# A change to a kernel

A Trainium2 kernel in Tile. Each change is traced through the code before it is run; then its result is given, and at the end why.

## The inputs

From the reference program:

~~~python
D_MODEL = 1024
BATCH = 1
SEQ = 128
DEPTH = 2
DEC_BATCH = 1
DEC_SEQ = 1024
PAST_LEN = 128
GRID_W = 64
N_EVEN = (DEPTH + 1) // 2
N_ODD = DEPTH // 2
HEAD_DIM = 64
ATTN_WIDTH = D_MODEL // 2
N_Q_HEADS = ATTN_WIDTH // HEAD_DIM
N_KV_HEADS = N_Q_HEADS // 4
Q_PER_KV = N_Q_HEADS // N_KV_HEADS
KV_WIDTH = N_KV_HEADS * HEAD_DIM
CONV_WIDTH = D_MODEL - ATTN_WIDTH
WINDOW = 128
BLOCK = 128
ROPE_BASE = 10000.0
ROPE_FREQS = HEAD_DIM // 4
ATTN_SCALE = HEAD_DIM ** -0.5
NEG = -1e30
POOL_WIDTH = D_MODEL
POOL_SIZES = (2, 4, 8, 16)
N_POOL_GROUPS = len(POOL_SIZES)
POOL_GROUP = POOL_WIDTH // N_POOL_GROUPS
EPS = 1e-6
EVEN_SIZES = (CONV_WIDTH, CONV_WIDTH, CONV_WIDTH, CONV_WIDTH, ATTN_WIDTH, KV_WIDTH, KV_WIDTH, ATTN_WIDTH)
EVEN_IN = sum(EVEN_SIZES)
EVEN_SPLITS = tuple(int(s) for s in np.cumsum(EVEN_SIZES)[:-1])
ODD_IN = 2 * POOL_WIDTH
kernel_name = "hybrid_diffusion_prefix_conv_swa_pool_step"
_first_inputs = setup_inputs
_narrow_inputs = setup_inputs
~~~

The reference program's inputs, by name, type and shape:

~~~text
x_prompt: float32 [1, 128, 1024]
x_sample: float32 [1, 1024, 1024]
cache_k: float32 [1, 1, 128, 2, 64]
cache_v: float32 [1, 1, 128, 2, 64]
c: float32 [1, 1024]
c_ctx: float32 [1024]
ada_w_e: float32 [1, 1024, 3072]
ada_b_e: float32 [1, 3072]
norm_g_e: float32 [1, 1024]
w_in_e: float32 [1, 1024, 3328]
conv_w: float32 [1, 3, 512]
conv_b: float32 [1, 512]
q_norm_g: float32 [1, 64]
k_norm_g: float32 [1, 64]
sink: float32 [1, 8]
w_out_e: float32 [1, 1024, 1024]
ada_w_o: float32 [1, 1024, 3072]
ada_b_o: float32 [1, 3072]
norm_g_o: float32 [1, 1024]
w_in_o: float32 [1, 1024, 2048]
pool_w: float32 [1, 4, 256, 256]
pool_scale: float32 [1, 1024]
w_out_o: float32 [1, 1024, 1024]
~~~

## The kernel

This version passes the check below. Parts that the changes do not touch are left out, as marked.

~~~python
from contextlib import ExitStack
import numpy as np
import concourse.bass as bass
import concourse.tile as tile
from concourse import mybir
from concourse._compat import with_exitstack
F32 = mybir.dt.float32
F32R = mybir.dt.float32r
AF = mybir.ActivationFunctionType
ALU = mybir.AluOpType
AX = mybir.AxisListType
PSUM = bass.MemoryType.PSUM
DRAM = bass.MemoryType.DRAM
P = 128
D = 1024
KT = D // P
NT = 9
CH = 384
NCH = 3
TOK = NT * P
NB = 8
EPS = 1e-6
NEG = -1e30
R_BE, R_GE, R_BO, R_GO, R_CW, R_CB, R_PS, R_END = 0, 24, 32, 56, 64, 76, 80, 88
U0, U1, UW = 8, 152, 1184
def f32(ap):
    return ap.bitcast(F32)
class Clock:
    def __init__(self):
        self.t, self.q, self.every = 0, {}, []
    def later(self, k, fn):
        self.q.setdefault(self.t + k, []).append(fn)
    def at(self, t, fn):
        self.q.setdefault(t, []).append(fn)
    def tick(self):
        self.t += 1
        for fn in self.q.pop(self.t, ()):
            fn()
        for fn in self.every:
            fn(self.t)
    def drain(self):
        while self.q:
            self.tick()
@with_exitstack
def trunk(ctx, tc, i, o):
    nc = tc.nc
    ctx.enter_context(tc.manual_schedule())
    S = ctx.enter_context(tc.tile_pool(name="S", bufs=1))
    ps = ctx.enter_context(tc.tile_pool(name="ps", bufs=1, space=PSUM))
    dram = ctx.enter_context(tc.tile_pool(name="dram", bufs=1, space=DRAM))
    V, A, T, G, Q = nc.vector, nc.scalar, nc.tensor, nc.gpsimd, nc.sync
    ck = Clock()
    later, tick = ck.later, ck.tick
    def acc(n=512):
        return ps.tile([P, n], F32, tag="acc", bufs=2, name="acc")
    def ptr(shape, dt=F32):
        return ps.tile(shape, dt, tag="tr", bufs=3, name="tr")
    def psc(n=512):
        return ps.tile([P, n], F32, tag="sc", bufs=2, name="sc")
    def po():
        return ps.tile([P, 512], F32, tag="o", bufs=1, name="po")
    def tt():
        return S.tile([P, 1024], F32, tag="t", bufs=2, name="t")
    def raw():
        return S.tile([P, 1024], F32, tag="raw", bufs=2, name="raw")
    def half_tile():
        return S.tile([P, 512], F32, tag="sg", bufs=2, name="sg")
    def wide():
        return S.tile([P, TOK], F32, tag="wide", bufs=1, name="wide")
    def split(hi, lo, src, eng=V):
        A.copy(hi, src)
        eng.tensor_tensor(out=lo, in0=src, in1=f32(hi), op=ALU.subtract)
    ident = S.tile([P, P], F32, name="ident")
    identr = S.tile([P, P], F32R, name="identr")
    ones2 = S.tile([P, 2], F32, name="ones2")
    onesr = S.tile([P, 2], F32R, name="onesr")
    mask = S.tile([P, 768], F32, name="mask")
    Lp = tc.tile_pool(name="L0", bufs=1, side="left")
    L = Lp.__enter__()
    crow = L.tile([16, P], F32, name="crow")
    colT = S.tile([P, R_END], F32, name="colT")
    bp1 = L.tile([P, 8], F32, name="bp1")
    gains = S.tile([P, 2, 64], F32, name="gains")
    sinkb = S.tile([P, 8], F32, name="sinkb")
    nsink = S.tile([P, 8], F32, name="nsink")
    epsc = S.tile([P, 1], F32, name="epsc")
    sc2 = S.tile([P, 2, KT], F32, name="sc2")
    c4 = L.tile([P, KT, 4], F32R, name="c4")
    c4f = L.tile([P, KT, 4], F32, name="c4f")
    ss = S.tile([P, 16], F32, name="ss")
    rstd = S.tile([P, 16], F32, name="rstd")
    sh_e = L.tile([P, KT, 2], F32, name="sh_e")
    s1_e = L.tile([P, KT, 2], F32, name="s1_e")
    sh_o = S.tile([P, KT, 2], F32, name="sh_o")
    s1_o = S.tile([P, KT, 2], F32, name="s1_o")
# ... lines 96 to 98 left out
    def load_rows(dst, r0, src):
        Q.dma_start(out=dst[r0:r0 + src.shape[0], :], in_=src)
    def vec(name):
        return i[name].rearrange("a (k p) -> (a k) p", p=P)
# ... lines 103 to 106 left out
    def x_rows(src_p, src_s, t):
        return src_p if t == 0 else src_s[(t - 1) * P:t * P, :]
    def rsqrt(r, sq, scale, n, eng=G):
        m = S.tile([P, 10], F32, tag="nm_", bufs=2, name="nm_")[:, :n]
        eng.tensor_scalar(out=m, in0=sq, scalar1=scale, scalar2=EPS, op0=ALU.mult, op1=ALU.add)
        A.activation(r, sq, AF.Sqrt, scale=scale, bias=epsc)
        V.reciprocal(out=r, in_=r)
        eng.tensor_tensor(out=m, in0=m, in1=r, op=ALU.mult)
        eng.tensor_tensor(out=m, in0=m, in1=r, op=ALU.mult)
        eng.tensor_scalar(out=m, in0=m, scalar1=-0.5, scalar2=1.5, op0=ALU.mult, op1=ALU.add)
        eng.tensor_tensor(out=r, in0=r, in1=m, op=ALU.mult)
    def preload(fn):
        A.activation(ss[:, 15:16], epsc, fn)
    class Stream:
        def __init__(self, srcs, eng=G):
            self.eng = eng
            self.srcs, self.n_f, self.n_s, self.raws, self.w = srcs, 0, 0, {}, {}
            self.limit = len(srcs)
        def fetch(self, upto):
            while self.n_f < min(upto, self.limit):
                r = raw()
                src = self.srcs[self.n_f]
                v = r.rearrange("p (a b) -> p a b", a=src.shape[1])
                Q.dma_start(out=v, in_=src)
                self.raws[self.n_f] = v
                self.n_f += 1
        def split(self, upto, pieces=1, home=None, eng=None, rest=None):
            while self.n_s < min(upto, self.limit):
# ... lines 135 to 137 left out
                wh = pool.tile(list(r.shape), F32R, tag=th, bufs=bufs, name="wh")
                wl = pool.tile(list(r.shape), F32R, tag=tl, bufs=bufs, name="wl")
# ... lines 140 to 150 left out
        def start(self, k):
            self.split(k + 1)
            return self.w.pop(k)
    def wsrc(w, c0, n=P):
        return w[:, c0:c0 + n].rearrange("(k p) c -> p k c", p=P)
    def mm3(p, kt, lh, ll, rh, rl, first, last):
        T.matmul(p, lh, rh, start=first, stop=False)
        T.matmul(p, lh, rl, start=False, stop=False)
        T.matmul(p, ll, rh, start=False, stop=last)
    def zchunk(w, c, hh, hl, done):
        wh, wl = w
        p = acc(CH)
        sl = slice(c * CH, (c + 1) * CH)
        for kt in range(KT):
            mm3(p, kt, wh[:, kt, :], wl[:, kt, :], hh[:, kt, sl], hl[:, kt, sl], kt == 0, kt == KT - 1)
            if kt == KT - 1:
                later(2, lambda: done(c, p))
            if kt % 2 == 1:
                tick()
    def ztile(st, job, hh, hl, done, chunks=range(NCH)):
        w = st.start(job)
        later(3, lambda: st.split(job + 2))
        for c in chunks:
            zchunk(w, c, hh, hl, done)
    win = i["w_in_e"][0]
    C_BG, C_CG, C_XS, C_GA, C_Q, C_GB = 0, 512, 1024, 1536, 2048, 2816
# ... lines 177 to 180 left out
    X0 = S.tile([P, 4, 1024], F32, tag="y", bufs=2, name="X0")
    X1 = S.tile([P, 4, 1024], F32, tag="y", bufs=2, name="X1")
# ... lines 183 to 185 left out
    ar = [S.tile([P, 4, 2 * D], F32, tag=tag, bufs=1, name="ar") for tag in ("hh", "hl")]
    araw = {kt: ar[kt // 4][:, kt % 4] for kt in range(KT)}
    def ada_load(kt):
        for c0, n in ((0, 2 * D),) if kt < KT - 1 else ((0, D), (D, D)):
            Q.dma_start(out=araw[kt][:, c0:c0 + n], in_=wae[kt * P:(kt + 1) * P, c0:c0 + n])
    def x_load(c):
        for t in range(3 * c, 3 * c + 3):
            Q.dma_start(out=xt[t], in_=x_rows(xp_dram, xs_dram, t))
    small = [(R_BE, vec("ada_b_e")), (R_GE, vec("norm_g_e")), (R_BO, vec("ada_b_o")), (R_GO, vec("norm_g_o")),
             (R_CW, i["conv_w"].rearrange("a w (k p) -> (a w k) p", p=P)), (R_CB, vec("conv_b")), (R_PS, vec("pool_scale"))]
    rows = []
    def small_load():
        r0, src = small[len(rows)]
        n = src.shape[0]
        rows.append((r0, n, L.tile([n, P], F32, name=f"rows{len(rows)}")))
        Q.dma_start(out=rows[-1][2], in_=src)
    CS = (1, 2, 0)
    x_load(CS[0])
# ... lines 204 to 220 left out
    def small_cols():
        pr = po()
        for r0, n, r in rows:
            T.transpose(pr[:, r0:r0 + n], r, ident[:n, :n])
        V.tensor_copy(colT, pr[:, :R_END])
        V.tensor_scalar(out=bp1, in0=colT[:, R_BE + 8:R_BE + 16], scalar1=1.0, scalar2=None, op0=ALU.add)
    junk = tt()
    junk2 = L.tile([P, D], F32, name="junk2")
    def square(t, eng=A):
        if eng is A:
            A.activation(junk, xt[t], AF.Square, accum_out=ss[:, t:t + 1])
        else:
            V.tensor_tensor_reduce(out=junk2, in0=xt[t], in1=xt[t], op0=ALU.mult, op1=ALU.add, scale=1.0, scalar=0.0, accum_out=ss[:, t:t + 1])
    def inv_rms(c, eng=G):
        t0 = 3 * c
        rsqrt(rstd[:, t0:t0 + 3], ss[:, t0:t0 + 3], 1.0 / D, 3, eng)
    def normed(t, act=False):
        if act:
            A.activation(xt[t], xt[t], AF.Copy, scale=rstd[:, t:t + 1])
        else:
            V.tensor_scalar(out=xt[t], in0=xt[t], scalar1=rstd[:, t:t + 1], scalar2=0.0, op0=ALU.mult, op1=ALU.add)
    ah, al = {}, {}
    def whole(kt, k):
        return k == 0 and kt in (0, 3, KT - 2, KT - 1)
    def ada_split(kt):
        r = araw[kt]
        for k in range(2):
            if whole(kt, k):
                continue
            h_, l_ = (L.tile([P, D], F32R, tag=tag, bufs=3, name=tag) for tag in ("ah", "al"))
            n = D if kt < KT - 1 else 512
            for a in range(0, D, n):
                split(h_[:, a:a + n], l_[:, a:a + n], r[:, k * D + a:k * D + a + n], V)
            ah[kt, k], al[kt, k] = h_, l_
    pa = [acc(), acc(), psc(), psc()]
    def ada_mm(kt, ks=(0, 1)):
        for k in ks:
            if whole(kt, k):
                for c in range(2):
                    T.matmul(pa[c][:4, :], c4f[:, kt, :], araw[kt][:, c * 512:(c + 1) * 512], start=(kt == 0), stop=(kt == KT - 1))
                continue
            parts = [ah.pop((kt, k)), al.pop((kt, k))]
            jobs = [(c, n) for n in range(2) for c in range(2)] if kt < KT - 1 else [(c, n) for c in range(2) for n in range(2)]
            for c, n in jobs:
                T.matmul(pa[2 * k + c][:4, :], c4[:, kt, :], parts[n][:, c * 512:(c + 1) * 512],
                         start=(kt == 0 and n == 0), stop=(kt == KT - 1 and n == 1))
    def ada_cols():
        r = L.tile([4, 2 * D], F32, name="row")
        bc = lambda ap: ap.unsqueeze(2).to_broadcast([P, KT, 2])
        pp = {1: po(), 0: ptr([P, 512])}
        def copies(k):
            for c in (2 * k, 2 * k + 1):
                dst = r[:, c * 512:(c + 1) * 512]
                if c % 2:
                    V.tensor_copy(dst, pa[c][:4, :])
                else:
                    A.copy(dst, pa[c][:4, :])
        def turn(k):
            for n in range(KT):
                T.transpose(pp[k][:, 4 * n:4 * n + 4], r[:, k * D + n * P:k * D + (n + 1) * P], ident[:4, :4])
        def total(k):
            m = pp[k][:, 64:64 + 2 * KT].rearrange("p (k c) -> p k c", c=2)
            V.reduce_sum(m, pp[k][:, :4 * KT].rearrange("p (k h c) -> p k c h", h=2, c=2), axis=AX.X)
            return m
        copies(0)
        turn(0)
        st_e.split(1, 2, home=(L, "ah", "al", 3))
        copies(1)
        turn(1)
        st_e.split(2, 2, rest=w1_low)
        w1_low[0](G)
        square(3 * CS[1])
        m = total(1)
        V.tensor_tensor(out=m, in0=m, in1=bc(bp1), op=ALU.add)
        V.tensor_tensor(out=s1_e, in0=m, in1=bc(colT[:, R_GE:R_GE + 8]), op=ALU.mult)
        m = total(0)
        V.tensor_tensor(out=sh_e, in0=m, in1=bc(colT[:, R_BE:R_BE + 8]), op=ALU.add)
    xps = {}
    def x_T(c, kt):
        p = ptr([P, 3, P])
        for k in range(3):
            T.transpose(p[:, k, :], xt[3 * c + k][:, kt * P:(kt + 1) * P], ident)
        xps[c, kt] = p.rearrange("p a b -> p (a b)")
    xT0 = L.tile([P, KT, CH], F32, name="xT0")
    def keep(kt):
        p = xps.pop((CS[0], kt))
        if kt % 4 == 3:
            V.tensor_copy(xT0[:, kt, :], p)
        else:
            A.copy(xT0[:, kt, :], p)
    hts = {}
    def on_v(c, kt):
        return (kt + (c == CS[0])) % 2 == 1
    def modulate(c, kt):
        p = xT0[:, kt, :] if c == CS[0] else xps.pop((c, kt))
        ht = hts[c, kt] = L.tile([P, CH], F32, tag="ht", bufs=3, name="ht")
        for lo, hi, cond in (((0, P, 0), (P, CH, 1)) if c == 0 else ((0, CH, 1),)):
            s_, b_ = s1_e[:, kt, cond:cond + 1], sh_e[:, kt, cond:cond + 1]
            if on_v(c, kt):
                V.tensor_scalar(out=ht[:, lo:hi], in0=p[:, lo:hi], scalar1=s_, scalar2=b_, op0=ALU.mult, op1=ALU.add)
            else:
                A.activation(ht[:, lo:hi], p[:, lo:hi], AF.Identity, scale=s_, bias=b_)
    def h_split(c, kt):
        cs = slice(c * CH, (c + 1) * CH)
        split(hh[:, kt, cs], hl[:, kt, cs], hts.pop((c, kt)), V if c == CS[0] or (c == CS[1] and 3 <= kt <= 5) else G)
    t0 = 3 * CS[0]
    square(t0)
    square(t0 + 1, V)
    square(t0 + 2)
    inv_rms(CS[0], V)
    for t in range(3):
        normed(t0 + t, t == 1)
    ada_split(0)
    def x_cols(ks):
        for k in ks:
            x_T(CS[0], k)
            keep(k)
    for kt in range(KT):
        if kt + 1 < KT:
            ada_split(kt + 1)
        if kt < KT - 2:
            ada_mm(kt)
        elif kt == KT - 2:
            ada_mm(kt, (0,))
            ada_mm(kt + 1, (0,))
            ada_mm(kt, (1,))
        else:
            ada_mm(kt, (1,))
        if kt < 4:
            x_cols((2 * kt, 2 * kt + 1))
        if kt == KT - 3:
            small_cols()
    hh = S.tile([P, KT, TOK], F32R, tag="hh", bufs=1, name="hh")
    hl = S.tile([P, KT, TOK], F32R, tag="hl", bufs=1, name="hl")
    order_0 = [(c, kt) for c in CS for kt in range(KT)]
    w1_low = []
    ada_cols()
    w01 = [st_e.start(0)]
    a0 = {}
    def first_done(c):
        if c == CS[0]:
            cv["p"] = wide()
        p = cv["p"][:, cs_(c)]
        A.copy(p, a0[c][0])
        V.tensor_tensor(out=p, in0=a0[c][1], in1=p, op=ALU.mult)
        if c == CS[2]:
            conv_pieces(0)
    def first_tiles():
        modulate(*order_0[0])
        h_split(*order_0[0])
        modulate(*order_0[1])
        w1_low[1](V)
        w01.append(st_e.start(1))
        a, b = 3 * CS[1], 3 * CS[2]
        extra = {0: [lambda: square(a + 1, V)], 1: [lambda: square(a + 2)], 2: [lambda: inv_rms(CS[1], V)],
                 3: [lambda: normed(a), lambda: normed(a + 1)], 4: [lambda: normed(a + 2)],
                 5: [lambda: square(b)], 7: [lambda: square(b + 1)], 9: [lambda: square(b + 2, V)], 10: [lambda: inv_rms(CS[2], V)],
                 11: [lambda: normed(b), lambda: normed(b + 1)], 12: [lambda: normed(b + 2)], 17: [lambda: st_e.split(3, eng=V)]}
        for n, (c, kt) in enumerate(order_0):
            if kt == 0:
                get = acc if c == CS[1] else psc
                a0[c] = [get(CH), get(CH)]
            sl = slice(c * CH, (c + 1) * CH)
            for z, (wh, wl) in zip(a0[c], w01):
                T.matmul(z, wh[:, kt, :], hh[:, kt, sl], start=kt == 0, stop=False)
                T.matmul(z, wl[:, kt, :], hh[:, kt, sl], start=False, stop=False)
            for z, (wh, wl) in zip(a0[c], w01):
                T.matmul(z, wh[:, kt, :], hl[:, kt, sl], start=False, stop=kt == KT - 1)
            if kt == KT - 1:
                later(2, lambda c=c: first_done(c))
            if n + 3 < len(order_0) and order_0[n + 3][0] != CS[0]:
                x_T(*order_0[n + 3])
            work = [lambda: h_split(*order_0[n + 1])] if n + 1 < len(order_0) else []
            if n + 2 < len(order_0):
                work.insert(0 if on_v(*order_0[n + 2]) else 1, lambda: modulate(*order_0[n + 2]))
            for f in work:
                f()
            for f in extra.get(n, ()):
                f()
            tick()
    cv = {}
    def cs_(c):
        return slice(c * CH, (c + 1) * CH)
    def conv_cg(j, c, z):
        if c == 0:
            cv["p"] = wide()
        A.copy(cv["p"][:, cs_(c)], z)
    def conv_piece(j, c):
        p, y = cv["p"], yc[:, j, :]
        w0_, w1_, w2_ = (colT[:, R_CW + 4 * k + j:R_CW + 4 * k + j + 1] for k in range(3))
        lo, hi = c * CH, (c + 1) * CH
        d = y[:, lo:hi] if j == 0 else half_tile()[:, :CH]
        A.activation(d, p[:, lo:hi], AF.Identity, scale=w1_, bias=colT[:, R_CB + j:R_CB + j + 1])
        def taps():
            for s0, s1 in ((0, P), (P, TOK)):
                for k, w in ((-1, w0_), (1, w2_)):
                    a, b = max(lo, s0, s0 - k), min(hi, s1, s1 - k)
                    if a < b:
                        V.scalar_tensor_tensor(out=d[:, a - lo:b - lo], in0=p[:, a + k:b + k], scalar=w, in1=d[:, a - lo:b - lo], op0=ALU.mult, op1=ALU.add)
            if j > 0:
                V.tensor_tensor(out=y[:, lo:hi], in0=y[:, lo:hi], in1=d, op=ALU.mult)
        later(1, taps)
    def conv_pieces(j):
        for k in range(NCH):
            later(1 + (3 if j < 3 else 1) * k, lambda k=k: conv_piece(j, k))
    def conv_xs(j, c, z):
        p = cv["p"]
        V.tensor_tensor(out=p[:, cs_(c)], in0=z, in1=p[:, cs_(c)], op=ALU.mult)
        if c == NCH - 1:
            conv_pieces(j)
    def conv_bg(j, c, z):
        V.tensor_tensor(out=yc[:, j, cs_(c)], in0=z, in1=yc[:, j, cs_(c)], op=ALU.mult)
    def conv_ga(j, c, z):
        if j > 0:
            A.activation(yc[:, j, cs_(c)], z, AF.Silu)
            return
        sg = half_tile()[:, :CH]
        A.activation(sg, z, AF.Silu)
        V.tensor_tensor(out=yc[:, j, cs_(c)], in0=yc[:, j, cs_(c)], in1=sg, op=ALU.mult)
    first_tiles()
    Lp.__exit__(None, None, None)
    Q.dma_start(out=mask, in_=i["k_mask"])
    Q.dma_start(out=gains[:, 0, :], in_=i["q_norm_g"].to_broadcast([P, 64]))
    Q.dma_start(out=gains[:, 1, :], in_=i["k_norm_g"].to_broadcast([P, 64]))
    Q.dma_start(out=sinkb, in_=i["sink"].to_broadcast([P, 8]))
    V.tensor_scalar(out=nsink, in0=sinkb, scalar1=-1.0, scalar2=None, op0=ALU.mult)
    class AdaSums:
        def __init__(self, groups, get, bufs, get_s, rows, get_b, apart):
            self.get, self.bufs, self.get_s, self.rows, self.loads, self.steps, self.aw = get, bufs, get_s, rows, [], [], {}
            self.get_b, self.b = get_b, {}
            for n, (src, third, half, bias, dst) in enumerate(groups):
                c0 = third * D + half * 512
                for kt in range(KT):
                    if kt % rows == 0:
                        self.loads.append((n, kt, src[kt * P:(kt + rows) * P, c0:c0 + 512].rearrange("(r p) c -> p r c", p=P)))
                    self.steps.append(lambda n=n, kt=kt: self.accum(n, kt))
                bias = None if bias is None else bias[0:1, third * D + half * 512:third * D + half * 512 + 512]
                fin = lambda cond, n=n, half=half, dst=dst: self.fin(n, cond, half, dst)
                if apart:
                    self.steps += [lambda n=n, bias=bias, fin=fin: (self.bias(n, bias), self.prep(n, 0), later(7, lambda: fin(0))),
                                   lambda n=n, fin=fin: (self.prep(n, 1), later(7, lambda: fin(1)))]
                else:
                    self.steps += [lambda n=n, bias=bias: (self.bias(n, bias), self.prep(n, 0)), lambda: None, lambda: None,
                                   lambda n=n, fin=fin: (fin(0), self.prep(n, 1)), lambda: None, lambda: None, lambda fin=fin: fin(1)]
            self.n_l = 0
        def fetch(self, upto):
            while self.n_l < min(upto, len(self.loads)):
                n, kt, src = self.loads[self.n_l]
                w = self.get().rearrange("p (r c) -> p r c", c=512)
                Q.dma_start(out=w, in_=src)
                for r in range(self.rows):
                    self.aw[n, kt + r] = w[:, r]
                self.n_l += 1
        def accum(self, n, kt):
            self.fetch((n * KT + kt) // self.rows + 1)
            w = self.aw.pop((n, kt))
            if kt == 0:
                self.p = [psc(), psc()]
            for cond in range(2):
                c = sc2[:, cond, kt:kt + 1]
                if kt == 0:
                    V.tensor_scalar(out=self.p[cond], in0=w, scalar1=c, scalar2=None, op0=ALU.mult)
                else:
                    V.scalar_tensor_tensor(out=self.p[cond], in0=w, scalar=c, in1=self.p[cond], op0=ALU.mult, op1=ALU.add)
            self.fetch((n * KT + kt + 1) // self.rows + self.bufs)
        def bias(self, n, src):
            self.s = {}
            if src is not None:
                self.b[n] = self.get_b()
                Q.dma_start(out=self.b[n][:1, :], in_=src)
        def prep(self, n, cond):
            self.s[n, cond] = self.get_s()
            split(self.s[n, cond][:, 0, :], self.s[n, cond][:, 1, :], self.p[cond])
        def fin(self, n, cond, half, dst):
            p = ptr([P, 512])
            s = self.s.pop((n, cond))
            for k in range(2):
                T.matmul(p[:2, :], onesr, s[:, k, :], start=(k == 0), stop=(k == 1))
            r = half_tile()
            if n not in self.b:
                A.copy(r[:1, :], p[:1, :])
            else:
                V.tensor_tensor(out=r[:1, :], in0=p[:1, :], in1=self.b[n][:1, :], op=ALU.add)
            Q.dma_start(out=dst[cond:cond + 1, half * 512:(half + 1) * 512], in_=r[:1, :])
        def hold(self):
            self.bufs = 0
        def move(self, get, bufs):
            self.get = get
            self.hold()
            while self.aw:
                self.pump()
            self.bufs = bufs
        def pump(self):
            if self.steps:
                self.steps.pop(0)()
    sums = {k: dram.tile([2, D], F32, name="sum_" + k) for k in ("gate_e", "sh", "sc", "gate_o")}
    Lp = tc.tile_pool(name="L1", bufs=1, side="left")
    L = Lp.__enter__()
    Ap = tc.tile_pool(name="A1", bufs=1, side="right")
    ada_pool = Ap.__enter__()
    Rp = tc.tile_pool(name="R1", bufs=1, side="right")
    R = Rp.__enter__()
    def aw_in(pool, tag, bufs):
        return lambda: pool.tile([P, 512], F32, tag=tag, bufs=bufs, name="aw")
    L1 = tc.tile_pool(name="L1w", bufs=1, side="left")
    ada = AdaSums([(wae, 2, h, i["ada_b_e"], sums["gate_e"]) for h in range(2)]
                  + [(i["ada_w_o"][0], th, h, None, sums[k]) for th, k in ((0, "sh"), (1, "sc")) for h in range(2)],
                  None, 5, lambda: ada_pool.tile([P, 2, 512], F32R, tag="as", bufs=2, name="as"), 1, None, True)
    wq_h = R.tile([P, KT, 512], F32R, name="wq_h")
    wq_l = R.tile([P, KT, 512], F32R, name="wq_l")
    wkv_h = L.tile([P, KT, 256], F32R, name="wkv_h")
    wkv_l = L.tile([P, KT, 256], F32R, name="wkv_l")
    Lw = L1.__enter__()
    ada.get, ada.get_b = aw_in(Lw, "aw", 5), lambda: Lw.tile([P, 512], F32, tag="b", bufs=1, name="b")
    yc = S.tile([P, 4, TOK], F32, tag="y", bufs=2, name="yc")
    qo = S.tile([P, NT, 4, P], F32, tag="y", bufs=2, name="qo")
    def load_cols(src, dst_h, dst_l, k0, nk, wait, eng=G):
        r = tt()
        v = r.rearrange("p (a b) -> p a b", a=nk)
        Q.dma_start(out=v, in_=src[k0 * P:(k0 + nk) * P, :].rearrange("(k p) c -> p k c", p=P))
        later(wait, lambda: split(dst_h[:, k0:k0 + nk, :], dst_l[:, k0:k0 + nk, :], v, eng))
    def out_gate(ft, c, z, batched):
        y = qo[:, 3 * c:3 * c + 3, ft, :]
        def fin(y, sg):
            A.activation(sg, sg if batched else z, AF.Silu)
            V.tensor_tensor(out=y, in0=y, in1=sg.rearrange("p (a b) -> p a b", b=P), op=ALU.mult)
        if not batched:
            fin(y, half_tile()[:, :CH])
            return
        if c == 0:
            cv["p"] = wide()
        p = cv["p"]
        A.copy(p[:, cs_(c)], z)
        if c == NCH - 1:
            later(1, lambda: fin(qo[:, :, ft, :], p))
    conv_parts = {"cg": conv_cg, "xs": conv_xs, "bg": conv_bg, "ga": conv_ga}
    def even_tile(n, batched=False):
        part, j = even_jobs[n]
        if part == "gb":
            ztile(st_e, n, hh, hl, lambda c, z: out_gate(j, c, z, batched))
        else:
            ztile(st_e, n, hh, hl, lambda c, z: conv_parts[part](j, c, z))
    pace = [3, (0, 1)]
    def pump_ada(t):
        if t % pace[0] in pace[1]:
            ada.pump()
    ada.fetch(ada.bufs)
    later(4, lambda: ck.every.append(pump_ada))
    qkv_loads = [(win[:, C_Q:C_Q + 512], wq_h, wq_l, 2 * k, 2) for k in range(4)]
    qkv_loads += [(win[:, C_Q + 512:C_Q + 768], wkv_h, wkv_l, 4 * k, 4) for k in range(2)]
    for n, a in enumerate(qkv_loads):
        later(12 + 7 * n, lambda a=a: load_cols(*a, 7))
    st_e.limit = 7
    for n in range(2, 7):
        if n == 4:
            pace[:] = [4, (0, 1, 2)]
        if n == 6:
            later(8, ada.hold)
        even_tile(n)
    pace[:] = [2, (0,)]
    ada.move(aw_in(S, "hi", 2), 2)
    L1.__exit__(None, None, None)
    L1 = tc.tile_pool(name="L1k", bufs=1, side="left")
    Lk = L1.__enter__()
    kn = Lk.tile([P, NT, P], F32, name="kn")
    vn = Lk.tile([P, NT, P], F32, name="vn")
    box = {}
    def load_rope():
        box["rope"] = S.tile([P, 2, NB, 64], F32, tag="wide", bufs=1, name="rope")
        Q.dma_start(out=box["rope"], in_=i["k_rope"])
    later(4, load_rope)
    def heads(ap):
        return ap.rearrange("p (h d) -> p h d", d=64)
    def qkv_tile(t):
        pq, pk = acc(), ptr([P, 256])
        sl = slice(t * P, (t + 1) * P)
        s10 = S.tile([P, 10], F32, tag="s10", bufs=2, name="s10")
        r10 = S.tile([P, 10], F32, tag="r10", bufs=2, name="r10")
        qn = Lk.tile([P, 640], F32, tag="qn", bufs=1, name="qn")
        q3 = heads(qn)
        qdst = qo[:, t].rearrange("p a b -> p (a b)")
        def e0():
            box["sq"] = tt()
            A.activation(box["sq"][:, 0:512], pq, AF.Square)
            V.tensor_tensor(out=q3[:, 0:8], in0=heads(pq), in1=gains[:, 0:1, :].to_broadcast([P, 8, 64]), op=ALU.mult)
        def e1():
            sq = box["sq"]
            A.activation(sq[:, 512:640], pk[:, 0:128], AF.Square)
            V.tensor_tensor(out=q3[:, 8:10], in0=heads(pk[:, 0:128]), in1=gains[:, 1:2, :].to_broadcast([P, 2, 64]), op=ALU.mult)
            A.copy(vn[:, t, :], pk[:, 128:256])
            V.reduce_sum(s10, heads(sq[:, :640]), axis=AX.X)
            rsqrt(r10, s10, 1.0 / 64, 10)
        def e2():
            if t == 0:
                box["n"] = [q3]
                return
            t2 = tt()
            rope = box["rope"]
            q5 = qn.rearrange("p (h a f d) -> p h a f d", a=2, f=2, d=16)
            r5 = t2[:, :640].rearrange("p (h a f d) -> p h a f d", a=2, f=2, d=16)
            sn = rope[:, 1, t - 1, :].rearrange("p (a f d) -> p a f d", a=2, f=2)
            for f in range(2):
                V.tensor_tensor(out=r5[:, :, :, f, :], in0=q5[:, :, :, 1 - f, :], in1=sn[:, :, f, :].unsqueeze(1).to_broadcast([P, 10, 2, 16]), op=ALU.mult)
            V.tensor_tensor(out=q3, in0=q3, in1=rope[:, 0, t - 1, :].unsqueeze(1).to_broadcast([P, 10, 64]), op=ALU.mult)
            V.tensor_tensor(out=t2[:, :640], in0=qn, in1=t2[:, :640], op=ALU.add)
            box.setdefault("n", []).append(heads(t2[:, :640]))
        def e3():
            n = box["n"].pop(0)
            if t >= NT - 2:
                kdst = heads(kn[:, t, :]).unsqueeze(2) if t < NT - 1 else kds[2][:, 3]
                e = kdst.shape[2]
                V.tensor_tensor(out=heads(qdst), in0=n[:, 0:8], in1=r10[:, 0:8].unsqueeze(2).to_broadcast([P, 8, 64]), op=ALU.mult)
                V.tensor_tensor(out=kdst, in0=n[:, 8:10].unsqueeze(2).to_broadcast([P, 2, e, 64]),
                                in1=r10[:, 8:10].unsqueeze(2).unsqueeze(3).to_broadcast([P, 2, e, 64]), op=ALU.mult)
            for h in range(10 if t < NT - 2 else 0):
                dst = qdst[:, h * 64:(h + 1) * 64] if h < 8 else kn[:, t, (h - 8) * 64:(h - 7) * 64]
                A.activation(dst, n[:, h, :], AF.Copy, scale=r10[:, h:h + 1])
            if t == 0:
                Q.dma_start(out=o["new_cache_k"][0, 0].rearrange("t h d -> t (h d)"), in_=kn[:, 0, :])
                Q.dma_start(out=o["new_cache_v"][0, 0].rearrange("t h d -> t (h d)"), in_=vn[:, 0, :])
            if t in KD_AT:
                KD_AT[t]()
        for kt in range(KT):
            mm3(pq, kt, hh[:, kt, sl], hl[:, kt, sl], wq_h[:, kt, :], wq_l[:, kt, :], kt == 0, kt == KT - 1)
            if kt % 2 == 1:
                if kt == KT - 1:
                    later(2, e0)
                tick()
        for kt in range(KT):
            mm3(pk, kt, hh[:, kt, sl], hl[:, kt, sl], wkv_h[:, kt, :], wkv_l[:, kt, :], kt == 0, kt == KT - 1)
            if kt % 4 == 3:
                if kt == KT - 1:
                    later(2, e1)
                    later(3, e2)
                    later(4 if t in (0, NT - 2, NT - 1) else 7, e3)
                tick()
    kds = []
    def kd_tile(get, srcs):
        kd = get().rearrange("p (b g e d) -> p b g e d", g=2, e=2, d=64)
        for b, src in srcs:
            for g in range(2):
                for e in range(2):
                    Q.dma_start(out=kd[:, b:b + src.shape[1], g, e, :], in_=src[:, :, g * 64:(g + 1) * 64])
        kds.append(kd)
    KD_AT = {0: lambda: kd_tile(half_tile, ((0, kn[:, 0:1, :]), (1, i["cache_k"][0].rearrange("b t h d -> t b (h d)")))),
             4: lambda: kd_tile(raw, ((0, kn[:, 1:5, :]),)), 7: lambda: kd_tile(raw, ((0, kn[:, 5:8, :]),))}
    def first_beside():
        st_e.limit = 8
        st_e.split(8)
    for t in range(NT):
        if t == 7:
            assert not ada.steps, len(ada.steps)
            ck.every.remove(pump_ada)
            while ada.steps:
                ada.pump()
            later(1, first_beside)
        qkv_tile(t)
    cols_o = S.tile([P, 2, 2, KT], F32, name="cols_o")
    def odd_cols():
        for n, key in enumerate(("sh", "sc")):
            for cond in range(2):
                Q.dma_start(out=cols_o[:, n, cond, :], in_=sums[key][cond].rearrange("(k p) -> p k", p=P))
    def odd_mod():
        sv, cvw = (cols_o[:, n].rearrange("p a k -> p k a") for n in range(2))
        bc = lambda r: colT[:, r:r + 8].unsqueeze(2).to_broadcast([P, KT, 2])
        V.tensor_tensor(out=sh_o, in0=sv, in1=bc(R_BO), op=ALU.add)
        V.tensor_tensor(out=s1_o, in0=cvw, in1=bc(R_BO + 8), op=ALU.add)
        V.scalar_tensor_tensor(out=s1_o, in0=s1_o, scalar=1.0, in1=bc(R_GO), op0=ALU.add, op1=ALU.mult)
    later(2, odd_cols)
    later(40, odd_mod)
    Rp.__exit__(None, None, None)
    Ap.__exit__(None, None, None)
    Rp = tc.tile_pool(name="R2", bufs=1, side="right")
    R = Rp.__enter__()
    kT = [R.tile([P, 2, 12 * P], F32R, name=f"kT{s}") for s in range(2)]
    vt = R.tile([P, 2, 10, 2, 64], F32R, name="vt")
    kvc = half_tile()
    vc = kvc[:, 0:128]
    Q.dma_start(out=vc, in_=i["cache_v"][0, 0].rearrange("t h d -> t (h d)"))
    C_POS, P_POS = (2, 5, 8), 11
    def col_of(b):
        return b + b // 2
    def cols(s, c0):
        return kT[s][:, :, c0 * P:(c0 + 1) * P]
    def v_split(v0, nb, src):
        dst = vt[:, :, v0:v0 + nb]
        split(dst[:, :, :, 0, :], dst[:, :, :, 1, :], src.rearrange("p b (g d) -> p g b d", g=2))
# ... lines 708 to 712 left out
        def place():
            split(cols(0, P_POS), cols(1, P_POS), p[:, 0])
            split(cols(0, C_POS[0]), cols(1, C_POS[0]), p[:, 1])
            for c in C_POS[1:]:
                A.copy(cols(0, c), f32(cols(0, C_POS[0])))
                V.tensor_copy(cols(1, c), f32(cols(1, C_POS[0])))
            v_split(9, 1, vn[:, 0:1, :])
            v_split(8, 1, vc.unsqueeze(1))
        later(1, place)
    def kv_half(half, g):
        p = ptr([P, 4, P])
        for b in range(4):
            T.transpose(p[:, b, :], kds[1 + half][:, b, g].rearrange("p a b -> p (a b)"), ident)
        def place():
            dst = [k[:, g, 6 * half * P:6 * (half + 1) * P].rearrange("p (a b) -> p a b", a=2)[:, :, 0:2 * P] for k in kT]
            split(*dst, p.rearrange("p (a c) b -> p a (c b)", a=2))
            if g == 1:
                v_split(4 * half, 4, vn[:, 1 + 4 * half:5 + 4 * half, :])
        later(1, place)
# ... lines 732 to 734 left out
    at = {}
    def segs(t):
        if t == 0:
            return P_POS, 1, [9], 256
        n = t - 1
        if n == 0:
            return 0, 3, [0, 1, 8], 384
        if n == NB - 1:
            return 8, 3, [8, n - 1, n], 0
        c0 = col_of(n - 1)
        order = [8 if c in C_POS else c - c // 3 for c in range(c0, c0 + 4)]
        return c0, 4, order, 128
    def nkeys(u):
        return segs(u[0])[1]
    def blocks(u):
        return segs(u[0])[2]
    ab = {}
    def att_bufs():
        ab["qT"] = S.tile([P, 2, 512], F32R, tag="t", bufs=2, name="qTb")
        ab["qd"] = S.tile([P, 2, 4, 2, 64], F32R, tag="t", bufs=2, name="qdb")
    def att_qd(u):
        t, g = u
        qd = ab["qd"][:, units.index(u) % 2]
        src = heads(qo[:, t, 2 * g:2 * g + 2, :].rearrange("p a b -> p (a b)"))
        split(qd[:, :, 0, :], qd[:, :, 1, :], src, G)
    def att_qT(u):
        p = ptr([P, 4, P], F32R)
        for h in range(4):
            T.transpose(p[:, h, :], ab["qd"][:, units.index(u) % 2, h].rearrange("p a b -> p (a b)"), identr)
        at[u, "pq"] = p
    def att_qc(u):
        qT = ab["qT"][:, units.index(u) % 2, :]
        A.copy(qT, f32(at.pop((u, "pq")).rearrange("p a b -> p (a b)")))
        at[u, "qT"] = qT
        for k in ("mx", "nm", "es", "dn"):
            at[u, k] = S.tile([P, 4], F32, tag=k, bufs=4, name=k)
    def att_sc(u, hs):
        t, g = u
        c0, n = segs(t)[:2]
        for h in hs:
            p = psc()
            for s in range(2):
                T.matmul(p[:, :n * P], at[u, "qT"][:, h * P:(h + 1) * P], kT[s][:, g, c0 * P:(c0 + n) * P], start=(s == 0), stop=(s == 1))
            at[u, "ps", h] = p
    def att_max(u, hs):
        t, g = u
        nk = nkeys(u) * P
        m0 = segs(t)[3]
        for h in hs:
            s = L.tile([P, 512], F32, tag="s", bufs=10, name="s")
            at[u, "s", h] = s
            V.tensor_tensor_reduce(out=s[:, :nk], in0=at.pop((u, "ps", h))[:, :nk], in1=mask[:, m0:m0 + nk],
                                   op0=ALU.add, op1=ALU.max, scale=1.0, scalar=-3e38, accum_out=at[u, "mx"][:, h:h + 1])
        hsl, gs = slice(hs[0], hs[-1] + 1), slice(4 * g + hs[0], 4 * g + hs[-1] + 1)
        V.scalar_tensor_tensor(out=at[u, "nm"][:, hsl], in0=at[u, "mx"][:, hsl], scalar=-0.125, in1=nsink[:, gs], op0=ALU.mult, op1=ALU.min)
    def att_exp(u, hs):
        nk = nkeys(u) * P
        for h in hs:
            s = at[u, "s", h][:, :nk]
            A.activation(s, s, AF.Exp, scale=0.125, bias=at[u, "nm"][:, h:h + 1], accum_out=at[u, "dn"][:, h:h + 1])
    def att_es(u):
        g = u[1]
        V.tensor_tensor(out=at[u, "es"], in0=at[u, "nm"], in1=sinkb[:, 4 * g:4 * g + 4], op=ALU.add)
    def att_ee(u):
        A.activation(at[u, "es"], at[u, "es"], AF.Exp)
    def att_den(u):
        V.tensor_tensor(out=at[u, "dn"], in0=at[u, "dn"], in1=at[u, "es"], op=ALU.add)
        V.reciprocal(out=at[u, "dn"], in_=at[u, "dn"])
    def att_p(u):
        nk = nkeys(u) * P
        for h in range(4):
            s = at[u, "s", h][:, :nk]
            G.tensor_scalar(out=s, in0=s, scalar1=at[u, "dn"][:, h:h + 1], scalar2=0.0, op0=ALU.mult, op1=ALU.add)
    def att_pT(u, kk):
        p = ptr([P, 4, P])
        for h in range(4):
            T.transpose(p[:, h, :], at[u, "s", h][:, kk * P:(kk + 1) * P], ident)
        at[u, "pp", kk] = p
    def att_pc(u, kk):
        pT = L.tile([P, 2, 512], F32R, tag="pT", bufs=3, name="pT")
        split(pT[:, 0, :], pT[:, 1, :], at.pop((u, "pp", kk)).rearrange("p a b -> p (a b)"))
        at[u, "pT", kk] = pT
    def att_av(u, kk):
        n = nkeys(u)
        if kk == 0:
            at[u, "o"] = po()
        v = vt[:, u[1], blocks(u)[kk]].rearrange("p a b -> p (a b)")
        pT = at.pop((u, "pT", kk))
        for s in range(2):
            T.matmul(at[u, "o"], v, pT[:, s, :], start=(kk == 0 and s == 0), stop=(kk == n - 1 and s == 1))
    def att_out(u):
        t, g = u
        tmp = L.tile([P, 2, P], F32, tag="om", bufs=1, name="om")
        p4 = at.pop((u, "o")).rearrange("p (f e q) -> p f e q", f=2, e=2)
        dst = qo[:, t, 2 * g:2 * g + 2, :]
        A.copy(tmp[0:64], p4[64:128, :, 0, :])
        A.copy(tmp[64:128], p4[0:64, :, 1, :])
        V.tensor_tensor(out=dst[0:64], in0=p4[0:64, :, 0, :], in1=tmp[0:64], op=ALU.add)
        V.tensor_tensor(out=dst[64:128], in0=p4[64:128, :, 1, :], in1=tmp[64:128], op=ALU.add)
# ... lines 834 to 854 left out
    def swap_L():
        nonlocal Lp, L
        L1.__exit__(None, None, None)
        Lp.__exit__(None, None, None)
        Lp = tc.tile_pool(name="L2", bufs=1, side="left")
        L = Lp.__enter__()
        att_bufs()
    t0 = ck.t + 10
    ck.at(t0, swap_L)
    def no_limit():
        st_e.limit = len(even_jobs)
        st_e.fetch(9)
# ... lines 867 to 874 left out
    def swap_pools(name):
        nonlocal Lp, Rp, L, R
        Lp.__exit__(None, None, None)
        Rp.__exit__(None, None, None)
        Lp = tc.tile_pool(name="L" + name, bufs=1, side="left")
        L = Lp.__enter__()
        Rp = tc.tile_pool(name="R" + name, bufs=1, side="right")
        R = Rp.__enter__()
    wo = {}
    def plan_wo(src, t0, gap, wait, name):
        def open_():
            swap_pools(name)
            for half, pool in enumerate((L, R)):
                wo[half] = (pool.tile([P, KT, 512], F32R, name=f"woh{half}"), pool.tile([P, KT, 512], F32R, name=f"wol{half}"))
        ck.at(t0, open_)
        for n in range(8):
            half, k = divmod(n, 4)
            ck.at(t0 + gap * n, lambda half=half, k=k: load_cols(src[:, half * 512:(half + 1) * 512], *wo[half], 2 * k, 2, wait, V))
    def ysplit(parts):
        yh = S.tile([P, KT, P], F32R, tag="hi", bufs=2, name="yh")
        yl = S.tile([P, KT, P], F32R, tag="lo", bufs=2, name="yl")
        for k, src in enumerate(parts):
            split(yh[:, 4 * k:4 * k + 4, :], yl[:, 4 * k:4 * k + 4, :], src)
        return yh, yl
    def load_gate(cond, key, dst):
        Q.dma_start(out=dst, in_=sums[key][cond:cond + 1, :].to_broadcast([P, D]))
    def out_phase(src_x, parts, gates, after, tail, n_t=NT, get_x=raw):
        def load_x(t):
            x = get_x()
            Q.dma_start(out=x, in_=src_x(t))
            return x
        nxt = [load_x(0), ysplit(parts(0))]
        for t in range(n_t):
            x, (yh, yl) = nxt
            gate = gates[0 if t == 0 else 1]
            def prefetch(t=t):
                nxt[:] = [load_x(t + 1), ysplit(parts(t + 1))]
            later(4, prefetch if t + 1 < n_t else tail)
            for c0, n in ((0, 512), (512, 512)):
                p = acc(n)
                hs = slice(c0, c0 + n)
                def evac(p=p, hs=hs, x=x, gate=gate, t=t):
                    tm = half_tile()[:, :hs.stop - hs.start]
                    V.tensor_tensor(out=tm, in0=p, in1=gate[:, hs], op=ALU.mult)
                    V.tensor_tensor(out=x[:, hs], in0=x[:, hs], in1=tm, op=ALU.add)
                    after(t, hs, x)
# ... lines 921 to 930 left out
    gate_p, gate_s = tt(), S.tile([P, D], F32, tag="wide", bufs=1, name="gate_s")
    load_gate(0, "gate_e", gate_p)
    load_gate(1, "gate_e", gate_s)
    y1d = dram.tile([TOK, D], F32, name="y1d")
    hh2 = S.tile([P, KT, TOK], F32R, tag="hh", bufs=1, name="hh2")
    hl2 = S.tile([P, KT, TOK], F32R, tag="hl", bufs=1, name="hl2")
# ... lines 937 to 942 left out
        def norm():
            Q.dma_start(out=y1d[sl, :], in_=x)
            xn = tt()
            A.activation(xn, x, AF.Square, accum_out=ss[:, t:t + 1])
            rsqrt(rstd[:, t:t + 1], ss[:, t:t + 1], 1.0 / D, 1, V)
            V.tensor_scalar(out=xn, in0=x, scalar1=rstd[:, t:t + 1], scalar2=None, op0=ALU.mult)
            st["xn"] = xn
        def trans(q):
            p = ptr([P, 4, P])
            for k in range(4):
                T.transpose(p[:, k, :], st["xn"][:, (4 * q + k) * P:(4 * q + k + 1) * P], ident)
            st[q] = p
        def mod(q):
            if q == 0:
                st["h"] = tt()
            for k in range(4):
                kt = 4 * q + k
                A.activation(st["h"][:, kt * P:(kt + 1) * P], st[q][:, k, :], AF.Identity,
                             scale=s1_o[:, kt, cond:cond + 1], bias=sh_o[:, kt, cond:cond + 1])
        def fin():
            hv = st["h"].rearrange("p (k t) -> p k t", t=P)
            V.tensor_copy(hh2[:, :, sl], hv)
            V.tensor_tensor(out=hl2[:, :, sl], in0=hv, in1=f32(hh2[:, :, sl]), op=ALU.subtract)
# ... lines 966 to 976 left out
    def st_o_first():
        st_o.fetch(1)
        later(3, lambda: st_o.split(1, 2))
    out_phase(lambda t: x_rows(xp_dram, xs_dram, t), lambda t: (yc[:, :, t * P:(t + 1) * P], qo[:, t]), (gate_p, gate_s), even_after, st_o_first)
    swap_pools("4")
    ptab = L.tile([P, 4, 2, 2, 8], F32, name="ptab")
    Q.dma_start(out=ptab, in_=i["k_ptab"])
    ada = AdaSums([(i["ada_w_o"][0], 2, h, i["ada_b_o"], sums["gate_o"]) for h in range(2)], tt, 1,
                  lambda: S.tile([P, 2, 512], F32R, tag="wide", bufs=1, name="as"), 2, half_tile, False)
    zT = [S.tile([P, 4, TOK], F32, tag="y", bufs=2, name=f"zT{k}") for k in range(2)]
    ub = [L.tile([P, UW], F32, name=f"u{k}") for k in range(3)]
# ... lines 988 to 991 left out
    def pool_w_load(gi):
        r = L.tile([P, 2, 256], F32, tag="pmr", bufs=1, name="pmr")
        Q.dma_start(out=r, in_=i["pool_w"][0, gi].rearrange("(k p) c -> p k c", p=P))
        def fin():
            wh = L.tile([P, 2, 256], F32R, tag="pmh", bufs=2, name="pmh")
            wl = L.tile([P, 2, 256], F32R, tag="pml", bufs=2, name="pml")
            split(wh, wl, r)
            pws[gi] = (wh, wl)
        later(15, fin)
    def pool_chain(k):
# ... lines 1002 to 1006 left out
        def add(step):
            n = UW - (2 << step) + 1
            if step == 0:
                pw["s"] = L.tile([P, UW], F32, tag="pw", bufs=2, name="pw")
                V.tensor_tensor(out=pw["s"][:, 0:n], in0=u[:, 0:n], in1=u[:, 1:n + 1], op=ALU.add)
            else:
                s, d = pw["s"], 1 << step
                V.tensor_tensor(out=s[:, 0:n], in0=s[:, 0:n], in1=s[:, d:n + d], op=ALU.add)
        def mean():
            s = pw["s"]
            for si, (x0, n) in enumerate(((U0 - hw, P), (U1 - hw, D))):
                for e, c0 in ((0, x0), (1, x0 + n - hw)):
                    V.tensor_tensor(out=s[:, c0:c0 + hw], in0=s[:, c0:c0 + hw], in1=ptab[:, gi, si, e, :hw], op=ALU.mult)
            V.scalar_tensor_tensor(out=s[:, a:b], in0=s[:, a:b], scalar=1.0 / w, in1=u[:, U0:U1 + D], op0=ALU.mult, op1=ALU.subtract)
        def fin():
            s = pw["s"]
            dh = R.tile([P, TOK], F32R, tag="dh", bufs=3, name="dh")
            dl = R.tile([P, TOK], F32R, tag="dl", bufs=3, name="dl")
            for dst, src, n in ((0, U0 - hw, P), (P, U1 - hw, D)):
                split(dh[:, dst:dst + n], dl[:, dst:dst + n], s[:, src:src + n])
            dts[k] = (dh, dl)
# ... lines 1028 to 1032 left out
    def u_done(k, c, z):
        u = ub[k % 3]
        if c == 0:
            A.copy(u[:, U0:U0 + P], z[:, :P])
            A.copy(u[:, U1:U1 + 256], z[:, P:])
        else:
            b = U1 + 256 + (c - 1) * CH
            A.copy(u[:, b:b + CH], z)
        done_u[k] = done_u.get(k, 0) + 1
        if done_u[k] == NCH:
            pool_chain(k)
    def pool_mix(gi):
        wh, wl = pws.pop(gi)
        dd = [dts.pop(2 * gi + e) for e in range(2)]
        def part(ct, c):
            ft = 2 * gi + ct
            cs, sl = slice(ct * P, (ct + 1) * P), slice(c * CH, (c + 1) * CH)
            p = acc(CH)
            for k2 in range(2):
                dh, dl = dd[k2]
                mm3(p, k2, wh[:, k2, cs], wl[:, k2, cs], dh[:, sl], dl[:, sl], k2 == 0, k2 == 1)
            later(2, lambda: A.activation(zT[ft // 4][:, ft % 4, sl], p, AF.Copy, scale=colT[:, R_PS + ft:R_PS + ft + 1]))
            tick()
        return [lambda ct=ct, c=c: part(ct, c) for ct in range(2) for c in range(NCH)]
    def mixed(parts, chunk):
        for c in range(NCH):
            for _ in range(2 if parts else 0):
                parts.pop(0)()
            chunk(c)
    def g_done(k, c, z):
        sg = half_tile()[:, :CH]
        A.activation(sg, z, AF.Silu)
        y = zT[k // 4][:, k % 4, c * CH:(c + 1) * CH]
        V.tensor_tensor(out=y, in0=y, in1=sg, op=ALU.mult)
    def pump_odd(t):
        if t % 2 == 0:
            ada.pump()
    td = dram.tile([4, 4, P, 512], F32, name="td")
    wow = i["w_out_o"][0]
    def plan_blocks(t0):
        def open_():
            swap_pools("5")
            for half, pool in enumerate((L, R)):
                wo[half] = (pool.tile([P, KT, 512], F32R, name=f"woh{half}"), pool.tile([P, KT, 512], F32R, name=f"wol{half}"))
        ck.at(t0, open_)
        def unit(j):
            r, sums_ = [], {}
            def load():
                for kt in (j, j + 4):
                    r.append(tt())
                    Q.dma_start(out=r[-1], in_=wow[kt * P:(kt + 1) * P, :])
            def weights(e, half):
                split(wo[half][0][:, j + 4 * e, :], wo[half][1][:, j + 4 * e, :], r[e][:, half * 512:(half + 1) * 512])
            def piece(ti):
                b11, b12, b21, b22 = (r[e][:, h * 512:(h + 1) * 512] for e in range(2) for h in range(2))
                if ti in (0, 2):
                    d = sums_[ti] = L.tile([P, 512], F32, tag="st", bufs=2, name="st")
                else:
                    d = {1: b11, 3: b21}[ti]
                a_, b_ = {0: (b12, b11), 1: (b22, sums_.get(0)), 2: (b22, b12), 3: (b21, b11)}[ti]
                V.tensor_tensor(out=d, in0=a_, in1=b_, op=ALU.subtract)
                Q.dma_start(out=td[ti, j], in_=d)
# ... lines 1095 to 1101 left out
    def odd_out():
        gate_p, gate_s = tt(), S.tile([P, D], F32, tag="wide", bufs=1, name="gate_s")
# ... lines 1104 to 1108 left out
        def open_blocks():
            ta, tb = (S.tile([P, 8192], F32R, tag=tag, bufs=1, name="tb") for tag in ("hh", "hl"))
            stage = []
            def load(ti, k):
                stage.append(raw())
                Q.dma_start(out=stage[-1].rearrange("p (k c) -> p k c", k=2), in_=td[ti, 2 * k:2 * k + 2].rearrange("k p c -> p k c"))
            def done(t_, k):
                split(t_[:, 0, 2 * k:2 * k + 2], t_[:, 1, 2 * k:2 * k + 2], stage.pop(0).rearrange("p (k c) -> p k c", k=2))
# ... lines 1117 to 1129 left out
        def load_xs(pr, e):
            xs[pr, e] = (raw(), ck.t)
            t = 1 + 2 * pr + e
            Q.dma_start(out=xs[pr, e][0], in_=y1d[t * P:(t + 1) * P, :])
        def y_(t, kh):
            return zT[kh][:, :, t * P:(t + 1) * P]
        n_a = [0]
        def slot():
            n_a[0] += 1
            return S.tile([P, 2, 4, P], F32R, tag=("hi", "lo")[n_a[0] % 2], bufs=2, name="ab")
        flat = lambda ap: ap.rearrange("p a b -> p (a b)")
        sf = {}
        def prep(pr, name):
# ... lines 1143 to 1146 left out
            if name == "p1":
                sf[pr] = [L.tile([P, 4, P], F32, tag="st", bufs=2, name="sf") for k in range(2)]
# ... lines 1149 to 1171 left out
        def out(pr, e, half, c, tm, store=True, c0=0, n=512):
            hs = slice(half * 512 + c0, half * 512 + c0 + n)
            V.tensor_tensor(out=tm, in0=c, in1=gate_s[:, hs], op=ALU.mult)
            def add():
                if (pr, e) not in xs or ck.t < xs[pr, e][1] + 3:
                    return later(1, add)
                x = xs[pr, e][0]
                V.tensor_tensor(out=x[:, hs], in0=x[:, hs], in1=tm, op=ALU.add)
                if store:
                    n_out[pr, e] = n_out.get((pr, e), 0) + 1
                    if n_out[pr, e] == 2 and pr < 3:
                        later(1, lambda: load_xs(pr + 1, e))
                    Q.dma_start(out=dst(1 + 2 * pr + e)[:, hs], in_=x[:, hs])
            add()
        def after(pr, name, p, c0=0):
# ... lines 1187 to 1189 left out
            if name == "p1":
                tmp[pr, "p1"] = half_tile()
                A.copy(tmp[pr, "p1"], p)
            elif name == "p2":
                add(p, p, tmp[pr, "p1"])
                out(pr, 0, 0, p, half_tile())
            elif name == "p6":
                u = tmp[pr, "u"] = tt()
                add(u[:, 0:512], p, tmp[pr, "p1"])
            elif name == "p7":
                add(u3, p, u2)
                if pr == 3:
                    c = half_tile()
                    out(pr, 1, 0, u3, c, store=False)
            elif name == "p5":
                add(u2, p, u2)
                add(p, p, u3)
                out(pr, 1, 1, p, half_tile())
            elif name == "p4":
                if pr == 3:
# ... lines 1210 to 1213 left out
            if name == "p3":
                tmp[pr, "p3"] = p
            if name in ("p3", "p5") and {(pr, "p3"), (pr, "p5")} <= seen:
                p = tmp[pr, "p3"]
                add(p, p, u2)
                out(pr, 0, 1, p, u2)
        def first_pair():
            for n in range(2):
                prep(*seq[n])
        later(1, open_blocks)
        def nothing():
            pass
# ... lines 1226 to 1241 left out
    def u_chunk(n, w, c):
        zchunk(w, c, hh2, hl2, lambda c_, z: u_done(order[n], c_, z))
    later(1, lambda: pool_w_load(3))
    w_a = st_o.start(0)
    def more(n, upto):
        st_o.limit = n
        st_o.fetch(upto)
# ... lines 1249 to 1260 left out
    for n in range(2, KT):
# ... lines 1262 to 1265 left out
        if n == 4:
            later(8, lambda: ck.every.append(pump_odd))
        mixed(pool_mix(order[n] // 2 + 2) if n % 2 == 0 and n > 2 else [], lambda c: u_chunk(n, w, c))
    for n in range(KT):
        if n == 1:
# ... lines 1271 to 1281 left out
_INS = ["x_prompt", "x_sample", "cache_k", "cache_v", "c", "c_ctx", "ada_w_e", "ada_b_e", "norm_g_e", "w_in_e",
        "conv_w", "conv_b", "q_norm_g", "k_norm_g", "sink", "w_out_e", "ada_w_o", "ada_b_o", "norm_g_o", "w_in_o",
        "pool_w", "pool_scale", "w_out_o"]
_OUTS = [("y_prompt", (1, 128, 1024)), ("y_sample", (1, 1024, 1024)), ("new_cache_k", (1, 1, 128, 2, 64)), ("new_cache_v", (1, 1, 128, 2, 64))]
# ... lines 1286 to 1309 left out
def kernel(**inputs):
# ... lines 1311 to 1318 left out
    for name, a in arrays.items():
        ins[name[3:]] = nc.dram_tensor(name, a.shape, mybir.dt.from_np(a.dtype), kind="ExternalInput").ap()
    for name, shape in _OUTS:
        outs[name] = nc.dram_tensor("out_" + name, shape, F32, kind="ExternalOutput").ap()
# ... lines 1323 to 1327 left out
~~~

## The check

Each version is built for the chip and then run in the instruction-level simulator with its race detector on. The run must end, and the outputs must be finite and agree with the reference within bounds. A version can fail by a data race, a semaphore race, a deadlock, NaN or inf, wrong values, a read of memory that it has not written, or a refusal by the build. The simulator fills memory that was never written with NaN and refuses most reads of bytes that still belong to an earlier tile. Tile gives a tile its slot at its first write; tiles of one tag take their slots in the order in which the code first writes them, while other ready work may be reordered; a deadlock over slots is found when the kernel is built. The race detector takes semaphore waits and drains, with what follows from them, as order. Queue order serves between TensorE's matmuls and transposes, except in the row-tile case below; on another engine it does not order a compute instruction's write after an earlier compute instruction's read, whatever the distance. It also counts as data races, when nothing orders them, two engines on one PSUM bank and 32-partition quadrant, reads included; two matmuls from different row tiles of one tiling mode into one bank and quadrant; and two Pool instructions in which different Q7 cores both read or both write the same 16 partitions, the cores being counted from each operand's start partition. A wait on an engine's compute instruction covers its earlier compute instructions. Most reads of SBUF or PSUM bytes last written under another tensor's name are refused, padding included.

## Change 1, to the kernel above

~~~diff
--- before.py
+++ after.py
@@ -496,7 +496,7 @@
             s = self.s.pop((n, cond))
             for k in range(2):
                 T.matmul(p[:2, :], onesr, s[:, k, :], start=(k == 0), stop=(k == 1))
-            r = half_tile()
+            r = self.get() if n in self.b and self.rows == 1 else half_tile()
             if n not in self.b:
                 A.copy(r[:1, :], p[:1, :])
             else:
~~~

### Trace

1. One hunk, in `AdaSums.fin`: `r` comes from `self.get()` instead of `half_tile()` when `n in self.b and self.rows == 1`. It touches tags "sg", "aw" (pool `Lw`, bufs 5) and "hi" (pool `S`, bufs 2). No PSUM bank, semaphore or index changes.

2. Which calls take the new branch? The first `AdaSums` has `rows` = 1. Its groups 0 and 1 carry `i["ada_b_e"]`, so `bias` fills `self.b[0]` and `self.b[1]`. Groups 2 to 5 have bias None. The second `AdaSums` has `rows` = 2 and keeps `half_tile()`. Four calls change: `fin` for n = 0, 1 and cond = 0, 1.

3. Which getter is live then? Each group has 10 steps: 8 `accum`, 2 `prep`. A `ztile` takes 3 × 4 = 12 ticks. With T the tick of `ada.fetch(ada.bufs)`, pumping starts at T+4. It runs at 2 of 3 ticks up to T+24, about 14 steps, then 3 of 4. Steps 9 and 10 fall near T+16 to T+18, so their fins come near T+23 to T+25. Step 20 falls near T+32, with its fin near T+39. `ada.hold` is at T+56 and `ada.move` at T+60. All four calls use `aw_in(Lw, "aw", 5)` with `self.bufs` = 5, while `Lw` is open. The shape is [P, 512] F32, the same as `half_tile()`, so no space is added.

4. How full is the tag? The start gives `fetch(5)`: loads 0 to 4. `accum(n, kt)` ends with `self.fetch((n * KT + kt + 1) // self.rows + self.bufs)`. `accum(0, 0)` reads load 0 and fetches up to 6, so load 5 takes load 0's slot. `accum(0, 4)` fetches up to 10. `accum(0, 7)` fetches up to 8 + 5 = 13, leaving loads 8 to 12 outstanding. After every `accum`, five tiles are written or queued and unread, against five slots. The tag has no spare slot.

5. Where does fin(0, cond 0) fall? It runs 7 ticks after step 9. Step 10 and three or four `accum(1, ·)` steps come in between. Take four: `accum(1, 3)` read load 11 and fetched up to 8 + 3 + 1 + 5 = 17. Loads 12 to 16 are outstanding, and all are written earlier in code order than `r`. With three steps the set is 11 to 15, with the same count.

6. Can `r` get a slot? Its first write is `V.tensor_tensor(out=r[:1, :], in0=p[:1, :], in1=self.b[n][:1, :], op=ALU.add)`. Tiles of one tag are first written in code order, so loads 12 to 16 take all five slots first. `r` is a sixth live tile and needs load 12 released. That happens in `accum(1, 4)`, through `V.scalar_tensor_tensor(out=self.p[cond], in0=w, ...)`, on the same engine and later in the code.

7. Could `accum(1, 4)` move ahead of the write of `r`? The kernel enters `tc.manual_schedule()`. The printed `Clock` with `later` and `tick` lays out the order of issue by hand. The Trainium skill, "PSUM — Partial Sum Buffer", states that the VectorE queue is strict FIFO. In code order, V holds the `r` add waiting for a slot, and the instruction that frees the slot stands behind it. That is a cycle.

8. Is there a data edge that forces the cycle even under reordering? `accum(1, 4)` reads load 12 and `self.p`, both written earlier. It does not read `r`, `p` or `b`. If ready work may pass the blocked add, load 12 is released, `r` takes the slot, and `Q.dma_start(out=dst[...], in_=r[:1, :])` frees it for load 17. The "b" tag (bufs 1) is loaded for group 1 at step 19, after both fins of group 0, so it adds no loop. The cycle therefore rests on V keeping code order.

9. Operands and contents. The add has one PSUM input and one SBUF input on partition 0 and writes SBUF in fp32, which is legal on V. `r[:1, :]` is written under the new tile before the DMA reads the same row, so no unwritten or stale bytes are read. The values are unchanged. `r` never enters `self.aw`, so `move` is unaffected. Removing four "sg" allocations only shortens the waits on that tag.

10. No race, stale read or wrong value follows from the change. The one fault is a sixth "aw" tile demanded at the first `fin` of group 0 while five prefetched tiles wait for later V reads. Under the manual schedule this should be found as a slot deadlock at build. A pass is possible only if the scheduler hoists the next `accum` above the add. The forecast is a deadlock.

Verdict before the run: it deadlocks (chance of passing: 22 in 100).

### Result

The version deadlocked.

~~~text
DeadlockException: Deadlock detected!
Tile aw_1006 (needed by I-1007, InstTensorTensor from kernel.py::503) is waiting for a slot of tag 'aw' (without tag= or offset=, a tile's tag is its name) of pool 'L1w' (bufs=5); all of that tag's slots are held by aw_897, aw_919, aw_965, aw_985, aw_995.
Tile acc_1155 (needed by I-1156, InstMatmult from kernel.py::157) is waiting for a slot of tag 'acc' (without tag= or offset=, a tile's tag is its name) of pool 'ps' (bufs=2); all of that tag's slots are held by acc_1073, acc_1111.
If the tiles on a line above must be live at the same time, raise bufs= for their tag or give some of them another tag.
  line 1323, in kernel: with tile.TileContext(nc) as tc:
~~~

## Trying a fix

Step 6 found this: aw_1006, the `r` written at line 503, is the sixth tile; aw_897 to aw_995 are the five prefetched loads. The `acc` line follows from the stall. Prefetch depth must drop below `bufs=5`; depth 4 spares one slot and adds no SBUF.

~~~diff
--- before.py
+++ after.py
@@ -526,5 +526,5 @@
     ada = AdaSums([(wae, 2, h, i["ada_b_e"], sums["gate_e"]) for h in range(2)]
                   + [(i["ada_w_o"][0], th, h, None, sums[k]) for th, k in ((0, "sh"), (1, "sc")) for h in range(2)],
-                  None, 5, lambda: ada_pool.tile([P, 2, 512], F32R, tag="as", bufs=2, name="as"), 1, None, True)
+                  None, 4, lambda: ada_pool.tile([P, 2, 512], F32R, tag="as", bufs=2, name="as"), 1, None, True)
     wq_h = R.tile([P, KT, 512], F32R, name="wq_h")
     wq_l = R.tile([P, KT, 512], F32R, name="wq_l")
~~~

Four unread loads plus `r` fill five slots. The second `r` may wait for the first one's store, which needs only earlier instructions. `move` drains about one step fewer, leaving about 16 of 60; seven `qkv_tile` calls give 42 ticks and 21 pumps, so the assertion on `ada.steps` should hold. Space is unchanged. The remaining risk is an order of DMA waits through left-out lines, which weighs little. Chance of passing: 90 in 100.

The patched version passed the check.

The run confirms that a prefetch depth of 4 leaves a slot for `r`; the assertion on `ada.steps` held in it too, and the patched version was not run on a chip. The patch cures the fault and keeps the change, giving up one load of prefetch. "Prefetch depth must drop below `bufs=5`" is too strong: six slots in `aw_in(Lw, "aw", 5)` would also serve if SBUF has room.

## Why change 1 failed

The deciding rule is the message's: tiles that are live together need as many slots or another tag. A prefetch that fills its tag can serve a temporary only if the read that frees a slot does not itself have to wait for the temporary's first write. Here it has to, because it stands later on V and V keeps its order.

In the passing kernel the prefetch is equally full, but each new load waits only on V reads earlier in the code, and `r` stands in tag "sg".

On a chip. The build stops while the instructions are being ordered, so no program exists and nothing reaches a chip.

The trace in hindsight. The forecast was right. Steps 4 and 6 decided it: no spare "aw" slot, and a release behind the blocked add on V.

Step 5's "three or four `accum(1, ·)` steps" is loose, and the four that it goes on to take is false. It is three: the six ticks between hold four pumps, one of them the second `prep`, and `fin` runs before any pump of its own tick. "Loads 12 to 16 are outstanding" should be 11 to 15. Step 6's "needs load 12 released" and its `accum(1, 4)` should be load 11 and `accum(1, 3)`. Steps 7 and 8 carry the same shift, and step 8's "load 17" is load 16. Step 4's "After every `accum`" holds only until `ada.hold`, which comes after `fin(0, cond 0)`. The count of five is unaffected. Step 1 lists tag "hi" among those touched, but all four changed calls run before `ada.move`, as step 3 found, so "hi" is not touched.

Step 7 inferred the effect of `tc.manual_schedule()` from the `Clock`. The result settles the doubt of steps 8 and 10: the next `accum` did not pass the add.

To carry over. When a temporary is moved into a tag that a prefetch stream uses, count that tag's unread tiles at the temporary's first write against `bufs`. If the tag is full, find the read that frees the next slot and check whether it stands later on the engine that makes that write, or depends on that write in another way.
